# A change to a kernel

A Trainium2 kernel in Tile. Each change is traced through the code before it is run; then its result is given, and at the end why.

## The inputs

From the reference program:

~~~python
D_MODEL = 1024
BATCH = 1
SEQ = 1024
DEPTH = 4
GRID_W = 64
CTX_LEN = 256
N_MIXERS = 3
HEAD_DIM = 64
MIX_WIDTH = D_MODEL
A_HEADS = 16
A_KV_HEADS = 4
A_GROUP = A_HEADS // A_KV_HEADS
A_IN = A_HEADS * HEAD_DIM + 2 * A_KV_HEADS * HEAD_DIM + MIX_WIDTH
B_HEADS = MIX_WIDTH // HEAD_DIM
WIN_H = 8
WIN_W = 16
B_IN = 3 * B_HEADS * HEAD_DIM + MIX_WIDTH
C_HEADS = MIX_WIDTH // (2 * HEAD_DIM)
C_V_DIM = 2 * HEAD_DIM
C_IN = 2 * C_HEADS * 2 * HEAD_DIM + C_HEADS * C_V_DIM + MIX_WIDTH
N_A = (DEPTH + 2) // 3
N_B = (DEPTH + 1) // 3
N_C = DEPTH // 3
Q_BLOCK = 128
QB_ROWS = Q_BLOCK // GRID_W
ROPE_BASE = 10000.0
EPS = 1e-6
NEG_INF = -1e30
kernel_name = "hybrid_dit_interleaved_gqa_na_diff"
_drawn_inputs = setup_inputs
def setup_inputs(seed: int = 0) -> dict:
    key = jax.random.key(seed)
    ks = jax.random.split(key, 28)
    f32 = jnp.float32
    def nrm(k, shape, scale):
        return jax.random.normal(k, shape, f32) * scale
    def gain(k, shape):
        return 1.0 + 0.02 * jax.random.normal(k, shape, f32)
    d_in = D_MODEL ** -0.5
    d_mix = MIX_WIDTH ** -0.5
    return {
        "x": nrm(ks[0], (BATCH, SEQ, D_MODEL), 1.0),
        "c": nrm(ks[1], (BATCH, D_MODEL), 1.0),
        "ctx": nrm(ks[2], (BATCH, CTX_LEN, D_MODEL), 1.0),
        "c_ctx": nrm(ks[3], (D_MODEL,), 1.0),
        "norm_g": gain(ks[4], (DEPTH, D_MODEL)),
        "ada_w": nrm(ks[5], (DEPTH, D_MODEL, 3 * D_MODEL), 0.5 * d_in),
        "ada_b": nrm(ks[6], (DEPTH, 3 * D_MODEL), 0.01),
        "a_w_in": nrm(ks[7], (N_A, D_MODEL, A_IN), d_in),
        "a_q_g": gain(ks[8], (N_A, HEAD_DIM)),
        "a_k_g": gain(ks[9], (N_A, HEAD_DIM)),
        "a_w_out": nrm(ks[10], (N_A, MIX_WIDTH, D_MODEL), d_mix),
        "b_w_in": nrm(ks[11], (N_B, D_MODEL, B_IN), d_in),
        "b_q_g": gain(ks[12], (N_B, HEAD_DIM)),
        "b_k_g": gain(ks[13], (N_B, HEAD_DIM)),
        "b_rpb": nrm(ks[14], (N_B, B_HEADS, 2 * WIN_H - 1, 2 * WIN_W - 1), 0.1),
        "b_w_out": nrm(ks[15], (N_B, MIX_WIDTH, D_MODEL), d_mix),
        "c_w_in": nrm(ks[16], (N_C, D_MODEL, C_IN), d_in),
        "c_q_g": gain(ks[17], (N_C, HEAD_DIM)),
        "c_k_g": gain(ks[18], (N_C, HEAD_DIM)),
        "c_lam_q1": nrm(ks[19], (N_C, HEAD_DIM), 0.1),
        "c_lam_k1": nrm(ks[20], (N_C, HEAD_DIM), 0.1),
        "c_lam_q2": nrm(ks[21], (N_C, HEAD_DIM), 0.1),
        "c_lam_k2": nrm(ks[22], (N_C, HEAD_DIM), 0.1),
        "c_subln_g": gain(ks[23], (N_C, C_V_DIM)),
        "c_w_out": nrm(ks[24], (N_C, MIX_WIDTH, D_MODEL), d_mix),
    }
def setup_inputs(seed=0):
    import zlib
    import numpy as np
    out = dict(_drawn_inputs(seed))
    spreads = {}
    factors = {'norm_g': 8.0,
     'ada_b': 7.758,
     'a_q_g': 8.0,
     'a_k_g': 8.0,
     'b_q_g': 8.0,
     'b_k_g': 8.0,
     'b_rpb': 8.0,
     'c_q_g': 8.0,
     'c_k_g': 8.0,
     'c_lam_q1': 8.0,
     'c_lam_k1': 8.0,
     'c_lam_q2': 8.0,
     'c_lam_k2': 8.0,
     'c_subln_g': 8.0}
    for name, (base, spread) in spreads.items():
        noise = np.random.default_rng([zlib.crc32(name.encode()), seed]).standard_normal(out[name].shape)
        drawn = base * np.exp(spread * noise) if base else spread * noise
        out[name] = __import__('jax').numpy.asarray(drawn.astype(out[name].dtype))
    for name, factor in factors.items():
        out[name] = (out[name] * factor).astype(out[name].dtype)
    return out
~~~

## The kernel

This version passes the check below. Parts that the changes do not touch are left out, as marked.

~~~python
import math
from contextlib import ExitStack
import numpy as np
import concourse.bass as bass
import concourse.tile as tile
from concourse import mybir
from concourse.masks import make_identity
from concourse._compat import with_exitstack
F32 = mybir.dt.float32
F32R = mybir.dt.float32r
BF16 = mybir.dt.bfloat16
AF = mybir.ActivationFunctionType
ALU = mybir.AluOpType
AX = mybir.AxisListType
PSUM = bass.MemoryType.PSUM
DRAM = bass.MemoryType.DRAM
P = 128
D = 1024
KT = D // P
SEQ = 1024
CTX = 256
TOK = SEQ + CTX
HD = 64
GRID_W = 64
ROWS = SEQ // GRID_W
WIN_H, WIN_W = 8, 16
DEPTH = 4
EPS = 1e-6
ROPE_BASE = 10000.0
GROUPS = ((0, 4), (4, 4), (8, 2))
RPAD = 136
RLEN = 768
COLS = ((0, 24), (8, 32), (24, 32), (40, 24))
TSPAN = 480
def shape_constants():
# ... lines 36 to 43 left out
    rope = np.stack([np.tile(cos, (1, 4)), np.tile(sin, (1, 4))]).astype(np.float32)
    row, col = t // GRID_W, t % GRID_W
    cs = np.clip(col - WIN_W // 2, 0, GRID_W - WIN_W)
    rs = np.clip(row - WIN_H // 2, 0, ROWS - WIN_H)
    nc_, nr_ = GRID_W - WIN_W + 1, ROWS - WIN_H + 1
    sel = np.zeros((nc_ + nr_, SEQ), np.float32)
    pen = np.full((nc_ + nr_ + 1, TOK), -1e30, np.float32)
    for i in range(nc_):
        sel[i] = cs == i
# ... lines 53 to 59 left out
    sel = np.stack([sel, sel[:, order]])
    pen = np.stack([pen, np.concatenate([pen[:, order], pen[:, SEQ:]], 1)])
# ... lines 62 to 68 left out
def hl(scr):
    return [(scr, 0, False), (scr, 1, False)]
NSEL = (GRID_W - WIN_W + 1) + (ROWS - WIN_H + 1)
class Net:
    def __init__(self, ctx, tc, ins, out, depth):
        self.tc, self.nc, self.ins, self.out, self.depth = tc, tc.nc, ins, out, depth
        nc = self.nc
        self.sb = ctx.enter_context(tc.tile_pool(name="sb", bufs=1))
        self.ps = ctx.enter_context(tc.tile_pool(name="ps", bufs=1, space=PSUM))
        self.dr = ctx.enter_context(tc.tile_pool(name="dr", bufs=1, space=DRAM))
        self.n = 0
        self.consts()
    WHOLES, HALVES = 42, 12
    def uid(self, s):
        self.n += 1
        return f"{s}_{self.n}"
    def slot(self, shape, dt=F32, name="g"):
        w = int(np.prod(shape[1:]))
        assert w <= 1024
        if w <= 512:
            t = self.sb.tile([P, 512], dt, tag="h", name=self.uid(name), bufs=self.HALVES)
        else:
            t = self.sb.tile([P, 1024], dt, tag="g", name=self.uid(name), bufs=self.WHOLES)
        t = t[: shape[0], :w]
        if len(shape) == 3:
            t = t.rearrange("p (a b) -> p a b", b=shape[2])
        elif len(shape) == 4:
            t = t.rearrange("p (a b c) -> p a b c", b=shape[2], c=shape[3])
        return t
    def small(self, shape, tag, bufs, dt=F32):
        return self.sb.tile(shape, dt, tag=tag, name=self.uid(tag), bufs=bufs)
    def pa(self, name="pa"):
        return self.ps.tile([P, 1024], F32, tag="pa", name=self.uid(name), bufs=3)
    def pb(self, name="pb"):
        return self.ps.tile([P, 512], F32, tag="pb", name=self.uid(name), bufs=2)
    def dram(self, shape, dt=F32, name="d"):
        n = self.uid(name)
        return self.dr.tile(shape, dt, tag=n, name=n, bufs=1)
    def dma(self, out, in_):
        if out.dtype == F32R:
            out = out.bitcast(F32)
        if in_.dtype == F32R:
            in_ = in_.bitcast(F32)
        self.nc.sync.dma_start(out, in_)
    def round_act(self, out, in_, scale=1.0):
        self.nc.scalar.activation(out, in_, AF.Copy, scale=scale)
    def round_pool(self, out, in_):
        self.nc.gpsimd.tensor_scalar(out=out, in0=in_, scalar1=1.0, scalar2=0.0, op0=ALU.mult, op1=ALU.add)
    def sub(self, out, a, b):
        self.nc.vector.tensor_tensor(out, a, b, op=ALU.subtract)
    def rsqrt(self, ss, n, scale, extra=None):
        nc = self.nc
        r = self.small([P, 16], "rstd", 6)[:, :n]
        if extra is None:
            nc.gpsimd.tensor_scalar(out=r, in0=ss, scalar1=scale, scalar2=EPS, op0=ALU.mult, op1=ALU.add)
        else:
            nc.gpsimd.tensor_tensor(extra, extra, extra, op=ALU.mult)
            nc.gpsimd.tensor_scalar(out=extra, in0=extra, scalar1=EPS, scalar2=0.0, op0=ALU.mult, op1=ALU.add)
            nc.gpsimd.tensor_scalar(out=r, in0=ss, scalar1=scale, scalar2=0.0, op0=ALU.mult, op1=ALU.add)
            nc.gpsimd.tensor_tensor(r, r, extra, op=ALU.add)
        nc.gpsimd.tensor_tensor(r, r, self.mhalf[:, :n], op=ALU.pow)
        return r
    def consts(self):
        nc, sb, ins = self.nc, self.sb, self.ins
        c = lambda shape, name, dt=F32: sb.tile(shape, dt, tag=name, name=name, bufs=1)
# ... lines 134 to 159 left out
    def ada_steps(self, l, parts=(0, 1, 2)):
        nc, ins = self.nc, self.ins
# ... lines 162 to 165 left out
        st = {}
        def load(part, k):
            w = self.slot([P, D], name="adaw")
            self.dma(w, ins["ada_w"][l, k * P : (k + 1) * P, part * D : (part + 1) * D])
            st[part, k] = w
        def mult(part, ks):
            if ks[0] == 0:
                st["acc"] = self.pa("ada")
            for h in range(2):
                for k in ks:
# ... lines 176 to 183 left out
                    )
        def rows(part):
            st["rows"] = self.slot([P, D], name="adar")
            nc.scalar.activation(st["rows"], st["acc"], AF.Copy)
            self.dma(st["rows"][2:3], ins["ada_b"][l : l + 1, part * D : (part + 1) * D])
# ... lines 189 to 222 left out
            def step(i=i):
                if i < len(todo):
                    for k in range(4):
                        load(todo[i][0], todo[i][1] * 4 + k)
                if i:
                    p, h = todo[i - 1]
                    mult(p, [h * 4 + k for k in range(4)])
# ... lines 230 to 235 left out
    def new_h(self):
        self.h = {}
    def norm_rows(self, xn, x):
        nc = self.nc
        junk = self.small([P, D], "junk", 1, BF16)
        ss = self.small([P, 16], "ss", 4)[:, :1]
        nc.scalar.activation(junk, x, AF.Square, accum_out=ss)
        nc.vector.tensor_scalar_mul(xn, x, self.rsqrt(ss, 1, 1.0 / D))
    def transposed(self, xn):
        pt = self.pa("xT")
        for k in range(KT):
            self.nc.tensor.transpose(pt[:, k * P : (k + 1) * P], xn[:, k * P : (k + 1) * P], self.ident)
        return pt.rearrange("p (k c) -> p k c", c=P)
# ... lines 249 to 278 left out
    def h_op(self, which, t, k):
        o = (t % 2) * P
        return self.h[t // 2, k // 4][which][:, k % 4, o : o + P]
    def weight_steps(self, w, c0, width):
        n = 1024 // width
        parts = []
        def step(a):
            raw = self.slot([P, n, width], name="wraw")
            self.dma(raw, w[a * n * P : (a + 1) * n * P, c0 : c0 + width].rearrange("(k p) c -> p k c", p=P))
            hi = self.slot([P, n, width], F32R, "whi")
            lo = self.slot([P, n, width], F32R, "wlo")
            self.round_pool(hi, raw)
            self.sub(lo, raw, hi)
            parts.append((hi, lo))
        return (lambda which, k: parts[k // n][which][:, k % n, :]), [lambda a=a: step(a) for a in range(KT // n)]
    def weights(self, w, c0, width):
        f, steps = self.weight_steps(w, c0, width)
        for x in steps:
            x()
        return f
    PROD = ((0, 0), (0, 1), (1, 0))
# ... lines 300 to 302 left out
        ps = self.pa("proj").rearrange("p (t c) -> p t c", c=256)[:, :n, :]
# ... lines 304 to 318 left out
        ps = self.proj_tokens(wop, g).rearrange("p t (h d) -> p (t h) d", d=HD)
# ... lines 320 to 325 left out
        nc.vector.tensor_tensor(y, ps, rstd.unsqueeze(2).to_broadcast([P, m, HD]), op=ALU.mult)
# ... lines 327 to 355 left out
        hi = self.slot([P, 2, n * P], F32R, "qkhi")
        lo = self.slot([P, 2, n * P], F32R, "qklo")
# ... lines 358 to 379 left out
    def proj_v(self, wop, g, scr):
        t0, n = g
        ps = self.proj_tokens(wop, g)
        v = self.slot([P, n, 256], name="v")
        self.nc.scalar.activation(v, ps, AF.Copy)
        self.dma(scr[t0 * P : (t0 + n) * P, :].rearrange("(t p) c -> p t c", p=P), v)
    def proj_z_tokens(self, wop, g, scr, gain):
        t0, n = g
        ps = self.proj_tokens(wop, g)
        z = self.slot([P, n, 256], name="z")
        self.nc.scalar.activation(z, ps, AF.Silu)
        z3 = z.rearrange("p t (h d) -> p (t h) d", d=P)
        self.nc.gpsimd.tensor_tensor(z3, z3, gain.unsqueeze(1).to_broadcast([P, n * 2, P]), op=ALU.mult)
        self.dma(scr[t0 * P : (t0 + n) * P, :].rearrange("(t p) c -> p t c", p=P), z)
# ... lines 394 to 396 left out
        ps = self.pa("zT")
# ... lines 398 to 411 left out
    def run_blocks(self, w, blocks, lag=2):
        late = []
        nxt = self.first_w
        for i, (c0, steps) in enumerate(blocks):
            wop = nxt
            if i + 1 < len(blocks):
                nxt = self.weights(w, blocks[i + 1][0], 256)
            for f, args in steps:
                late.append(f(wop, *args()) if callable(args) else f(wop, *args))
                if len(late) > lag:
                    g = late.pop(0)
                    if g is not None:
                        g()
        for g in late:
            if g is not None:
                g()
    class Heads:
        def __init__(self, net, name, parts=2, w=TOK, swap=False):
            self.t = net.dram([4, parts, HD, w], F32R, name)
            self.parts, self.w, self.swap = parts, w, swap
        def ap(self, off, ap):
            return bass.AP(tensor=self.t.tensor, offset=self.t.offset + off, ap=ap)
        def at(self, i, part):
            if self.parts == 1:
                part = 0
            elif self.swap:
                part = 1 - part
            return (i * self.parts + part) * HD * self.w
        def write(self, part, b, t0, n):
            w = self.w
            return self.ap(self.at(2 * b, part) + t0, [[self.parts * HD * w, 2], [w, HD], [1, n]])
        def one(self, i, part, t0, n, heads=1):
            w = self.w
            ap = [[w, HD], [1, n]]
            if heads > 1:
                ap.insert(1, [self.parts * HD * w, heads])
            return self.ap(self.at(i, part) + t0, ap)
        def both(self, i, t0, n, heads=1):
            w = self.w
            ap = [[w, 2 * HD], [1, n]]
            if heads > 1:
                ap.insert(1, [2 * HD * w, heads])
            return self.ap(i * 2 * HD * w + t0, ap)
        def twice(self, i, part, t0, n):
            return self.ap(self.at(i, part) + t0, [[0, 2], [self.w, HD], [1, n]])
    def load_k(self, scr, i, n):
        nc = self.nc
        kc = self.slot([P, 2, n, CTX], F32R, "kc")
        self.dma(kc[:, 0], scr.both(i, SEQ, CTX, heads=n))
        self.dma(kc[0:HD, 1], scr.one(i, 0, SEQ, CTX, heads=n))
        nc.gpsimd.memset(kc[HD : HD + 1, 1].bitcast(F32), 1.0)
        out = []
        for h in range(n):
            k1 = self.slot([P, SEQ], F32R, "k1")
            k2 = self.slot([HD + 1, SEQ], F32R, "k2")
            self.dma(k1, scr.both(i + h, 0, SEQ))
            self.dma(k2[0:HD], scr.one(i + h, 0, 0, SEQ))
            nc.gpsimd.memset(k2[HD : HD + 1].bitcast(F32), 1.0)
            out.append(((k1, k2), kc[:, :, h, :]))
        return out
    @staticmethod
    def k_op(K, which, kt):
        lat, kc = K
        if kt < 8:
            return lat[which][:, kt * P : (kt + 1) * P]
        return kc[:, which, (kt - 8) * P : (kt - 7) * P]
    def load_q(self, scr, heads, t0, n):
        q1 = self.slot([P, 2, n], F32R, "q1")
        q2 = self.slot([HD + 1, 2, n], F32R, "q2")
        for hh, i in enumerate(heads):
            self.dma(q1[:, hh, :], scr.twice(i, 0, t0, n))
        self.dma(q2[0:HD], scr.one(heads[0], 1, t0, n, heads=2))
        return q1, q2
    def max_rows(self, M, n, dst, wide=False):
        nc = self.nc
        mm = self.small([P, 32], "mm", 2)[:, :n]
        nc.vector.tensor_reduce(out=mm, in_=M, axis=AX.X, op=ALU.max)
        pt = self.pa("mT") if wide else self.pb("mT")
        nc.tensor.transpose(pt[:n, :P], mm, self.ident)
        mr = self.small([32, P], "mr", 2, F32R)
        nc.scalar.activation(mr[:n], pt[:n, :P], AF.Copy, scale=-1.0)
        for d, lo, hi in dst:
            self.dma(d, mr[lo:hi])
    def split_out(self, og, scr, pair, t0, n):
        hi = self.slot([P, n], F32R, "oghi")
        lo = self.slot([P, n], F32R, "oglo")
        self.round_pool(hi, og)
        self.sub(lo, og, hi)
        for d, src in zip(scr, (hi, lo)):
            self.dma(d[:, pair, :n], src)
    def inverse(self, s, n):
        nc = self.nc
        r = self.slot([P, n], name="r0")
        nc.scalar.activation(r, s, AF.Ln)
        nc.scalar.activation(r, r, AF.Exp, scale=-1.0)
        nc.gpsimd.tensor_tensor(s, s, r, op=ALU.mult)
        nc.vector.scalar_tensor_tensor(out=r, in0=s, scalar=-2.0, in1=r, op0=ALU.add, op1=ALU.mult)
        return r
    class Unit:
        pass
    def softmax_unit(self, qscr, heads, Ks, vsrc, zscr, ogscr, pair, t0, n, kts, finish):
# ... lines 513 to 516 left out
        st = {}
        def load():
            st["q"] = self.load_q(qscr, heads, t0, n)
            st["K"] = Ks()
            st["M"] = self.small([P, 8, 2], "M", 2)
            st["v"] = vsrc()
        def max_lat(hh, qt):
            q1 = st["q"][0]
            ps = self.pa("sl")
            k1 = st["K"][hh][0][0]
            for c in range(2):
                nc.tensor.matmul(
                    ps[:, c * 512 : c * 512 + 512],
                    q1[:, hh, qt * P : (qt + 1) * P],
                    k1[:, c * 512 : c * 512 + 512],
                    start=True,
                    stop=True,
                )
            nc.vector.tensor_reduce(out=st["M"][:, hh * nq + qt, 0:1], in_=ps, axis=AX.X, op=ALU.max)
        def max_ctx(hh):
            q1 = st["q"][0]
            ps = self.pa("sc").rearrange("p (q k) -> p q k", k=CTX)
            kc = st["K"][hh][1]
            for qt in range(nq):
                nc.tensor.matmul(ps[:, qt, :], q1[:, hh, qt * P : (qt + 1) * P], kc[:, 0, :], start=True, stop=True)
            o = st["M"][:, hh * nq : (hh + 1) * nq, 1 if lat else 0]
            nc.vector.tensor_reduce(out=o, in_=ps[:, :nq, :], axis=AX.X, op=ALU.max)
        def rows():
            q2 = st["q"][1]
            d = q2[HD : HD + 1].rearrange("o h q -> o (h q)")
            self.max_rows(st["M"][:, : 2 * nq, : 2 if lat else 1], 2 * nq, [(d, 0, 2 * nq)])
        def scores(j, kt):
# ... lines 549 to 553 left out
            for hh in range(2):
                K = st["K"][hh]
# ... lines 556 to 562 left out
        u.load, u.rows = load, rows
        u.maxima = [lambda h=h, q=q: max_lat(h, q) for h in range(2) for q in range(nq)] if lat else []
        u.maxima += [lambda h=h: max_ctx(h) for h in range(2)]
        u.body, u.end = finish(st, scores, kts, n, nq, pair, t0, zscr, ogscr)
        return u
    def finish_chunk(self, o, accs, n, t0, zscr, ogscr, pair, wide=False):
        nc = self.nc
        sp = (self.pa("sum") if wide else self.pb("sum"))[:, :n]
        for a, acc in enumerate(accs):
            for hh in range(2):
                nc.tensor.matmul(
                    sp[hh * HD : (hh + 1) * HD, :],
                    self.ones[:, :HD],
                    acc[:, hh, :],
                    start=a == 0,
                    stop=a == len(accs) - 1,
                    tile_position=(0, hh * HD),
                )
        s = self.slot([P, n], name="s")
        nc.scalar.activation(s, sp, AF.Copy)
        z = self.slot([P, n], name="zl")
        self.dma(z, zscr[:, pair % 2, t0 : t0 + n])
        og = self.slot([P, n], name="og")
        nc.vector.tensor_tensor(og, o, z, op=ALU.mult)
        r = self.inverse(s, n)
        nc.vector.scalar_tensor_tensor(out=og, in0=og, scalar=-1.0, in1=r, op0=ALU.mult, op1=ALU.mult)
        self.split_out(og, ogscr, pair, t0, n)
    def finish_plain(self, st, scores, kts, n, nq, pair, t0, zscr, ogscr):
        nc = self.nc
        N = len(kts)
# ... lines 593 to 612 left out
        def body(j, kt):
            scores(j, kt)
            if j > 0:
                pv(j - 1, kts[j - 1])
            if j == N - 1:
                pv(j, kt)
        def end():
            accs = [st["acc", s] for s in range(2) if ("acc", s) in st]
            self.finish_chunk(st["o"], accs, n, t0, zscr, ogscr, pair)
        return [lambda j=j, kt=kt: body(j, kt) for j, kt in enumerate(kts)], end
    LEAD = 5
    def run_units(self, units, extra=()):
        pre = self.nc.scalar.preload_act_table_set("natural_log_exp_and_others")
        self.tc.keep_in_program_order(pre)
        ev = []
        t, prev = 0.0, 8.0
        for u in units:
            n = len(u.body)
            first = t - self.LEAD - prev
            ev.append((first - 6, u.load))
            if hasattr(u, "load2"):
                ev.append((t - self.LEAD - 2, u.load2))
            for i, m in enumerate(u.maxima):
                ev.append((first + prev * (i + 0.5) / len(u.maxima), m))
            ev.append((t - self.LEAD, u.rows))
            for i, b in enumerate(u.body):
                ev.append((t + i, b))
            ev.append((t + n + 0.5, u.end))
            t, prev = t + n, n
        for lo, hi, steps in extra:
            for i, x in enumerate(steps):
                ev.append((t * (lo + (hi - lo) * (i + 0.5) / len(steps)), x))
        for _, f in sorted(ev, key=lambda e: e[0]):
            f()
    def out_proj(self, l, wop, og, tiles):
# ... lines 648 to 650 left out
        self.new_h()
        new = {t: self.out[t * P : (t + 1) * P, :] if last else self.dram([P, D], name="xres") for t in tiles}
        def load(h, t):
            s = 0 if t < 8 else 1
            cs = slice(h * 512, h * 512 + 512)
            c, o = (t // 4, (t % 4) * P) if t < 8 else (2, (t - 8) * P)
            ot = []
            for w_ in range(2):
                a = self.slot([P, 8, P], F32R, "ogt")
                self.dma(a, og[c][w_][:, :, o : o + P])
                ot.append(a)
            if s not in gts:
                gts[s] = self.slot([P, D], name="gt")
                self.dma(gts[s], self.gate[l][s])
            if h == 0 or last:
                full = x = self.slot([P, 512], name="xo")
            else:
                full = self.slot([P, D], name="xo")
                self.dma(full[:, :512], new[t][:, :512])
                x = full[:, cs]
            self.dma(x, self.xres[t][:, cs])
            return ot, full, x
# ... lines 673 to 703 left out
    def first_block(self, l):
        kind, j = l % 3, l // 3
        return (self.ins[("a_w_in", "b_w_in", "c_w_in")[kind]][j], 1024, 256)
# ... lines 707 to 709 left out
        self.dma(gb, bass.AP(tensor=g.tensor, offset=g.offset, ap=[[0, P], [1, HD]]))
# ... lines 711 to 728 left out
    def layer_a(self, l, j, need_ctx, extra):
        ins = self.ins
# ... lines 731 to 739 left out
        def q_args(b, g):
            if not qtab:
                qtab.append(self.rope_tables(qg))
            return (g, hl(qscr[b])) + qtab[0]
        blocks = [(1024, [(self.proj_qk, (g, hl(kscr)) + ktab) for g in GROUPS])]
        blocks.append((1280, [(self.proj_v, (g, vscr)) for g in GROUPS]))
# ... lines 746 to 754 left out
        def vload():
            if not vt:
                for t0, n in GROUPS:
                    s = self.slot([P, n, 256], name="vl")
                    self.dma(s, vscr[t0 * P : (t0 + n) * P, :].rearrange("(t p) c -> p t c", p=P))
                    vt.append(s)
        cache = {}
        units = []
        def kget(g):
            if g not in cache:
                cache[g] = self.load_k(kscr, g, 1)
            return cache[g] * 2
        for g in range(4):
            def vsrc(g=g):
                vload()
                return lambda hh, kt: vt[kt // 4][:, kt % 4, g * HD : (g + 1) * HD]
            todo = [(c * 512, 512, list(range(10)), pr, og[c]) for c in range(2) for pr in range(2)]
            if need_ctx:
                todo += [(SEQ, CTX, [8, 9], pr, og[2]) for pr in range(2)]
            for t0, n, kts, pr, o in todo:
                units.append(
# ... lines 776 to 782 left out
    def bias_tables(self, rpb):
        nc = self.nc
        nh = rpb.shape[0]
        fwd = self.slot([nh, RLEN], name="rpbf")
        nc.vector.memset(fwd, 0.0)
        self.dma(
            fwd[:, RPAD : RPAD + 480].rearrange("h (r c) -> h r c", c=32)[:, :, 0:31], rpb
        )
        nc.vector.tensor_scalar_mul(fwd, fwd, HD**0.5)
        rev = self.slot([nh, RLEN], name="rpbr")
        nc.vector.tensor_copy(rev, fwd[:, ::-1])
        out = []
        for a in (fwd, rev):
            d = self.dram([nh, RLEN], name="rpb")
            self.dma(d, a)
            out.append(d)
        return out
    def load_bias(self, dst, tabs, h, i):
        d = tabs[1 - i]
        o = (RLEN - RPAD - 32 * 3 - 7 - TSPAN, RPAD + 32 * 10 + 23 + 1 - TSPAN)[i]
        self.dma(
            dst, bass.AP(tensor=d.tensor, offset=d.offset + h * RLEN + o, ap=[[32, 8], [1, 16], [1, TSPAN]])
        )
    MROW = HD + NSEL
    def unit_b(self, q, k, i0, tabs, h0, vsrc, zscr, ogs, pair, need_ctx):
        nc = self.nc
        u = self.Unit()
        st = {}
        R = self.MROW
        SC = HD**-0.5
        grid = lambda a: a.rearrange("p (r c) -> p r c", c=GRID_W)
        NM = 20 if need_ctx else 16
        def load():
            for hh in range(2):
                q2t = self.slot([R, SEQ], F32R, "q2t")
                self.dma(q2t[0:HD], q["t"].one(i0 + hh, 0, 0, SEQ))
                self.dma(q2t[HD:R], self.sel[1])
                k2n = self.slot([R, SEQ], F32R, "k2n")
                self.dma(k2n[0:HD], k["n"].one(i0 + hh, 0, 0, SEQ))
                self.dma(k2n[HD:R], self.pen[0, :NSEL, :SEQ])
                st["max", hh] = (q2t, k2n)
            c = self.slot([P, 4, CTX], F32R, "kc")
            self.dma(c[:, 0:2, :], k["t"].both(i0, SEQ, CTX, heads=2))
            self.dma(c[0:HD, 2:4, :], k["t"].one(i0, 0, SEQ, CTX, heads=2))
            for hh in range(2):
                self.dma(c[HD : R + 1, 2 + hh, :], self.pen[0, :, SEQ:])
            st["c"] = c
            st["T"] = []
            for i in range(2):
                T = self.slot([P, 2, TSPAN], name="bias")
                for hh in range(2):
                    self.load_bias(T[:, hh, :], tabs, h0 + hh, i)
                st["T"].append(T.rearrange("p h (r c) -> p h r c", c=32)[:, :, ::-1, ::-1])
            if need_ctx:
                qc = self.slot([P, 4, CTX], F32R, "qc")
                self.dma(qc[:, 0:2, :], q["n"].both(i0, SEQ, CTX, heads=2))
                self.dma(qc[0:HD, 2:4, :], q["n"].one(i0, 0, SEQ, CTX, heads=2))
                for hh in range(2):
                    self.dma(qc[HD:R, 2 + hh, :], self.sel[0, :, :CTX])
                st["qc"] = qc
            st["M"] = self.small([P, 20, 2], "Mb", 2)
        def load2():
            for hh in range(2):
                q1 = self.slot([P, SEQ], F32R, "q1")
                self.dma(q1, q["n"].both(i0 + hh, 0, SEQ))
                q2 = self.slot([R + 1, SEQ], F32R, "q2")
                self.dma(q2[0:HD], q["n"].one(i0 + hh, 0, 0, SEQ))
                self.dma(q2[HD:R], self.sel[0])
                k1 = self.slot([P, SEQ], F32R, "k1")
                self.dma(k1, k["t"].both(i0 + hh, 0, SEQ))
                k2 = self.slot([R + 1, SEQ], F32R, "k2")
                self.dma(k2[0:HD], k["t"].one(i0 + hh, 0, 0, SEQ))
                self.dma(k2[HD : R + 1], self.pen[1, :, :SEQ])
                st["h", hh] = (q1, q2, k1, k2)
            st["v"] = vsrc()
        def max_lat(j, half):
            r0, nr = (0, 11) if half == 0 else (4, 12)
            c0, ncol = COLS[j]
            qt = half * 4 + j
            n = nr * ncol
            ps = self.pa("sl").rearrange("p (h n) -> p h n", h=2)
            for hh in range(2):
                q2t, k2n = st["max", hh]
                nc.tensor.matmul(
                    ps[:, hh, :n],
                    q2t[:, qt * P : (qt + 1) * P],
                    grid(k2n)[:, r0 : r0 + nr, c0 : c0 + ncol],
                    start=True,
                    stop=True,
                )
            for hh in range(2):
                T = st["T"][0][:, hh, r0 - half * 8 + 4 :, c0 - j * 16 + 8 :][:, :nr, :ncol]
                junk = self.small([P, 384], "sj", 2)[:, :n].rearrange("p (r c) -> p r c", c=ncol)
                nc.vector.tensor_tensor_reduce(
                    out=junk, in0=ps[:, hh, :n].rearrange("p (r c) -> p r c", c=ncol), in1=T, scale=1.0,
                    scalar=-3e38, op0=ALU.add, op1=ALU.max, accum_out=st["M"][:, hh * 8 + j * 2 + half, 0:1],
                )
        def max_ctx(hh, half):
            ps = self.pa("sc").rearrange("p (q k) -> p q k", k=CTX)
            for j in range(2):
                for a in range(2):
                    qt = a * 4 + half * 2 + j
                    nc.tensor.matmul(
                        ps[:, j * 2 + a, :], st["max", hh][0][:, qt * P : (qt + 1) * P], st["c"][0:R, 2 + hh, :],
                        start=True, stop=True,
                    )
            o = st["M"][:, hh * 8 + half * 4 : hh * 8 + half * 4 + 4, 1]
            nc.vector.tensor_reduce(out=o, in_=ps, axis=AX.X, op=ALU.max)
        def max_cq():
            ps = self.pa("sc").rearrange("p (q k) -> p q k", k=CTX)
            for hh in range(2):
                for i in range(2):
                    nc.tensor.matmul(
                        ps[:, hh * 2 + i, :], st["qc"][0:R, 2 + hh, i * P : (i + 1) * P], st["c"][0:R, 2 + hh, :],
                        start=True, stop=True,
                    )
            nc.vector.tensor_reduce(out=st["M"][:, 16:20, 0], in_=ps, axis=AX.X, op=ALU.max)
            nc.vector.tensor_copy(st["M"][:, 16:20, 1], st["M"][:, 16:20, 0])
        def rows():
            dst = []
            for hh in range(2):
                q2 = grid(st["h", hh][1][R : R + 1])
                for j in range(4):
                    i = hh * 8 + j * 2
                    dst.append((q2[:, :, j * 16 : j * 16 + 16], i, i + 2))
            if need_ctx:
                dst.append((st["qc"][R : R + 1, 2:4, :].rearrange("o h q -> o (h q)"), 16, 20))
            self.max_rows(st["M"][:, :NM, :], NM, dst, wide=True)
        def cq(kt):
            ps = self.pa("st").rearrange("p (h q) -> p h q", q=CTX)
            ks = slice(kt * P, (kt + 1) * P)
            for hh in range(2):
                nc.tensor.matmul(ps[:, hh, :], st["c"][:, hh, ks], st["qc"][:, hh, :], start=True, stop=False)
                nc.tensor.matmul(
                    ps[:, hh, :], st["c"][0 : R + 1, 2 + hh, ks], st["qc"][0 : R + 1, 2 + hh, :], start=False, stop=True
                )
            p = self.slot([P, 2, CTX], name="p")
            nc.scalar.activation(p, ps[:, 0:2, :], AF.Exp, scale=SC)
            st["cq", kt] = p
        def cq_end():
            o = self.pa("oc")[:, :CTX]
            for kt in range(2):
                for hh in range(2):
                    nc.tensor.matmul(
                        o[hh * HD : (hh + 1) * HD, :], st["v"](hh, 8 + kt), st["cq", kt][:, hh, :],
                        start=kt == 0, stop=kt == 1, tile_position=(0, hh * HD),
                    )
            self.finish_chunk(o, [st["cq", 0], st["cq", 1]], CTX, SEQ, zscr, ogs[2], pair, wide=True)
        def scores_ctx(kt, chunk):
            ps = self.pa("st").rearrange("p (h q) -> p h q", h=2)
            ks, cs = slice(kt * P, (kt + 1) * P), slice(chunk * 512, chunk * 512 + 512)
            for hh in range(2):
                q1, q2 = st["h", hh][:2]
                nc.tensor.matmul(ps[:, hh, :], st["c"][:, hh, ks], q1[:, cs], start=True, stop=False)
                nc.tensor.matmul(ps[:, hh, :], st["c"][0 : R + 1, 2 + hh, ks], q2[:, cs], start=False, stop=True)
            p = self.slot([P, 2, 512], name="p")
            nc.scalar.activation(p, ps, AF.Exp, scale=SC)
            st["pc", kt, chunk] = p
        def pv_ctx(chunk):
            o = st["o", chunk] = self.pb("o")
            for kt in range(2):
                for hh in range(2):
                    nc.tensor.matmul(
                        o[hh * HD : (hh + 1) * HD, :], st["v"](hh, 8 + kt), st["pc", kt, chunk][:, hh, :],
                        start=kt == 0, stop=False, tile_position=(0, hh * HD), skip_group_check=True,
                    )
            a = st["acc", chunk] = st["pc", 0, chunk]
            nc.gpsimd.tensor_tensor(a, a, st["pc", 1, chunk], op=ALU.add)
        def geom(half, j):
            r0, nr = (0, 12) if half == 0 else (5, 11)
            return (r0, nr) + COLS[j]
        def scores_lat(half, j):
            r0, nr, c0, ncol = geom(half, j)
            n = nr * ncol
            ps = self.pa("st").rearrange("p (h q) -> p h q", h=2)[:, :, :n]
            ks = slice((half * 4 + j) * P, (half * 4 + j + 1) * P)
            for hh in range(2):
                q1, q2, k1, k2 = st["h", hh]
                qs = lambda a: grid(a)[:, r0 : r0 + nr, c0 : c0 + ncol]
                nc.tensor.matmul(ps[:, hh, :], k1[:, ks], qs(q1), start=True, stop=False)
                nc.tensor.matmul(ps[:, hh, :], k2[:, ks], qs(q2), start=False, stop=True)
            T = st["T"][1][:, :, r0 - half * 8 + 3 :, c0 - j * 16 + 8 :][:, :, :nr, :ncol]
            p = self.slot([P, 2, nr, ncol], name="p")
            nc.vector.tensor_tensor(p, ps.rearrange("p h (r c) -> p h r c", c=ncol), T, op=ALU.add)
            nc.scalar.activation(p, p, AF.Exp, scale=SC)
            st["pl"] = p
        def pv_lat(half, j):
            r0, nr, c0, ncol = geom(half, j)
            p = st["pl"]
            for b in range(2):
                a, z = max(r0, b * 8), min(r0 + nr, b * 8 + 8)
                for hh in range(2):
                    nc.tensor.matmul(
                        grid(st["o", b][hh * HD : (hh + 1) * HD, :])[:, a - b * 8 : z - b * 8, c0 : c0 + ncol],
                        st["v"](hh, ("t", half * 4 + j)),
                        p[:, hh, a - r0 : z - r0, :],
                        start=False, stop=True, tile_position=(0, hh * HD), skip_group_check=True,
                    )
                acc = st["acc", b].rearrange("p h (r c) -> p h r c", c=GRID_W)
                acc = acc[:, :, a - b * 8 : z - b * 8, c0 : c0 + ncol]
                nc.gpsimd.tensor_tensor(acc, acc, p[:, :, a - r0 : z - r0, :], op=ALU.add)
        def end():
            for b in range(2):
                self.finish_chunk(st["o", b], [st["acc", b]], 512, b * 512, zscr, ogs[b], pair, wide=True)
        u.load, u.load2, u.rows, u.end = load, load2, rows, end
        u.maxima = [lambda j=j, h=h: max_lat(j, h) for j in range(4) for h in range(2)]
        u.maxima += [lambda h=h, a=a: max_ctx(h, a) for h in range(2) for a in range(2)]
        u.body = []
        if need_ctx:
            u.maxima.append(max_cq)
            u.body += [lambda: cq(0), lambda: (cq(1), cq_end())]
        lat = [(a, j) for a in range(2) for j in range(4)]
        calls = [[lambda k=k, c=c: scores_ctx(k, c)] for c in range(2) for k in range(2)]
        calls[2].append(lambda: pv_ctx(0))
# ... lines 997 to 1003 left out
    def layer_b(self, l, j, need_ctx, extra):
        ins, nc = self.ins, self.nc
# ... lines 1006 to 1012 left out
        H = self.Heads
        kscr = [{"n": H(self, "kn", 1, SEQ), "t": H(self, "kt", swap=True)} for _ in range(4)]
        qscr = [{"n": H(self, "qn"), "t": H(self, "qt", 1, SEQ)} for _ in range(4)]
        kout = lambda d: [(d["n"], 0, False), (d["t"], 0, True), (d["t"], 1, True)]
        qout = lambda d: [(d["n"], 0, False), (d["n"], 1, False), (d["t"], 0, True)]
        vscr = [self.dram([TOK, 256], name="v") for _ in range(4)]
        zscr = [self.dram([P, 2, TOK], name="z") for _ in range(4)]
        blocks = []
        for b in range(4):
            blocks.append((1024 + b * 256, [(self.proj_qk, (g, kout(kscr[b]), None, gains[1])) for g in GROUPS]))
            blocks.append((b * 256, [(self.proj_qk, (g, qout(qscr[b]), None, gains[0])) for g in qgroups]))
            blocks.append((2048 + b * 256, [(self.proj_v, (g, vscr[b])) for g in GROUPS]))
        for b in range(4):
            blocks.append(
                (3072 + b * 256, [(self.proj_z_feats, (h, g, zscr[b])) for h in range(2) for g in qgroups])
            )
        self.run_blocks(w, blocks)
        og = [[self.dram([P, 8, 512], F32R, "og") for _ in range(2)] for _ in range(3)]
        self.sel = self.dram([2, NSEL, SEQ], F32R, "sel")
        self.pen = self.dram([2, NSEL + 1, TOK], F32R, "pen")
        for dst, src, w in ((self.sel, ins["sel"], SEQ), (self.pen, ins["pen"], TOK)):
            for o in range(2):
                for c0 in range(0, w, 1024):
                    n = min(1024, w - c0)
                    raw = self.slot([src.shape[1], n], name="raw")
                    self.dma(raw, src[o, :, c0 : c0 + n])
                    r = self.slot([src.shape[1], n], F32R, name="rawr")
                    nc.vector.tensor_copy(r, raw)
                    self.dma(dst[o, :, c0 : c0 + n], r)
        tabs = self.bias_tables(ins["b_rpb"][j])
        cache = {}
        def vget(b):
            if b not in cache:
                vt, vx = [], []
                for half in range(2):
                    s = self.slot([P, 4, 256], name="vl")
                    vt.append(s)
                    d = vscr[b]
                    for jj in range(4):
                        off = d.offset + (half * 8 * GRID_W + jj * 16) * 256
                        self.dma(
                            s[:, jj, :],
                            bass.AP(tensor=d.tensor, offset=off, ap=[[GRID_W * 256, 8], [256, 16], [1, 256]]),
                        )
                s = self.slot([P, 2, 256], name="vl")
                self.dma(s, vscr[b][SEQ:, :].rearrange("(t p) c -> p t c", p=P))
                cache[b] = (vt, s)
            return cache[b]
# ... lines 1061 to 1063 left out
                def vsrc(b=b, pr=pr):
                    vt, vc = vget(b)
                    def v(hh, kt):
                        c = slice((2 * pr + hh) * HD, (2 * pr + hh + 1) * HD)
                        if isinstance(kt, tuple):
                            return vt[kt[1] // 4][:, kt[1] % 4, c]
                        return vc[:, kt - 8, c]
                    return v
# ... lines 1072 to 1079 left out
        nc, ins = self.nc, self.ins
# ... lines 1081 to 1094 left out
    def finish_c(self, st, scores, kts, n, nq, pair, t0, zscr, ogscr):
        nc = self.nc
        N = len(kts)
        def body(j, kt):
# ... lines 1099 to 1108 left out
            else:
                a = st["acc", side]
                eng.tensor_tensor(a, a, p, op=ALU.add)
        def end():
            sp = self.pa("sum").rearrange("p (m q) -> p m q", m=2)[:, :, :n]
            for a in range(2):
                for m in range(2):
                    nc.tensor.matmul(
                        sp[:, m, :], self.ones, st["acc", a][:, m, :], start=a == 0, stop=a == 1, skip_group_check=True
                    )
            s = self.slot([P, 2, n], name="s")
            nc.scalar.activation(s, sp, AF.Copy)
            r = self.slot([P, n], name="r0")
            nc.scalar.activation(r, s[:, 1, :], AF.Ln)
            nc.scalar.activation(r, r, AF.Exp, scale=-1.0)
            nc.gpsimd.tensor_tensor(s[:, 1, :], s[:, 1, :], r, op=ALU.mult)
            nc.vector.scalar_tensor_tensor(out=r, in0=s[:, 1, :], scalar=-2.0, in1=r, op0=ALU.add, op1=ALU.mult)
            nc.vector.scalar_tensor_tensor(
                out=r, in0=r, scalar=self.lam, in1=s[:, 0, :], op0=ALU.mult, op1=ALU.mult
            )
            st8 = self.pb("s0T").rearrange("p (q c) -> p q c", q=4)[:, :nq, :]
            for q in range(nq):
                nc.tensor.transpose(st8[:, q, :], s[:, 0, q * P : (q + 1) * P], self.ident)
            s0 = self.small([P, 16], "s0", 4)[:, :nq]
            nc.vector.tensor_copy(s0, st8[:, :, 0])
            o = self.pb("o").rearrange("p (q d) -> p q d", d=P)[:, :nq, :]
            for j, kt in enumerate(kts):
                p = st["p", j]
                eng = nc.gpsimd if j % 2 else nc.vector
                eng.tensor_tensor(p[:, 1, :], p[:, 1, :], r, op=ALU.mult)
                eng.tensor_tensor(p[:, 0, :], p[:, 0, :], p[:, 1, :], op=ALU.add)
                for q in range(nq):
                    nc.tensor.matmul(
                        o[:, q, :], p[:, 0, q * P : (q + 1) * P], st["v"](kt), start=j == 0 and q == 0, stop=j == N - 1, skip_group_check=True
                    )
            sq = self.slot([P, nq, P], name="sq")
            nc.scalar.activation(sq, o, AF.Square)
            ss = self.small([P, 16], "ss", 4)[:, :nq]
            nc.vector.tensor_reduce(out=ss, in_=sq, axis=AX.X, op=ALU.add)
            rstd = self.rsqrt(ss, nq, 1.0 / P, extra=s0)
            y = self.slot([P, nq, P], name="y")
            nc.vector.tensor_tensor(y, o, rstd.unsqueeze(2).to_broadcast([P, nq, P]), op=ALU.mult)
            z = self.slot([P, nq, P], name="zl")
            self.dma(
                z,
                zscr[t0 : t0 + n, (pair % 2) * P : (pair % 2 + 1) * P].rearrange("(q p) d -> p q d", p=P),
            )
            nc.gpsimd.tensor_tensor(y, y, z, op=ALU.mult)
            pt = self.pb("oT")[:, :n]
            for q in range(nq):
                nc.tensor.transpose(pt[:, q * P : (q + 1) * P], y[:, q, :], self.ident)
            hi = self.slot([P, n], F32R, "oghi")
            lo = self.slot([P, n], F32R, "oglo")
            self.round_act(hi, pt)
            self.sub(lo, pt, hi)
            for d, src in zip(ogscr, (hi, lo)):
                self.dma(d[:, pair, :n], src)
        return [lambda j=j, kt=kt: body(j, kt) for j, kt in enumerate(kts)], end
    def layer_c(self, l, j, need_ctx, extra):
        ins, nc = self.ins, self.nc
# ... lines 1169 to 1173 left out
        self.dma(sg, bass.AP(tensor=g.tensor, offset=g.offset + j * P, ap=[[0, P], [1, P]]))
# ... lines 1175 to 1181 left out
        def q_args(b, g):
            if not qtab:
                qtab.append(self.rope_tables(ins["c_q_g"][j : j + 1]))
            return (g, hl(qscr[b])) + qtab[0]
# ... lines 1186 to 1199 left out
        def kget(b, i):
            if (b, i) not in kc:
                kc[b, i] = self.load_k(kscr[b], i, 2)
            return kc[b, i]
        def vget(b):
            if b not in vc:
                vc[b] = []
                for t0, n in GROUPS:
                    s = self.slot([P, n, 256], name="vl")
                    self.dma(s, vscr[b][t0 * P : (t0 + n) * P, :].rearrange("(t p) c -> p t c", p=P))
                    vc[b].append(s)
            return vc[b]
# ... lines 1212 to 1214 left out
                def vsrc(b=b, pr=pr):
                    vt = vget(b)
                    return lambda kt: vt[kt // 4][:, kt % 4, pr * P : (pr + 1) * P]
# ... lines 1218 to 1230 left out
        ins, depth = self.ins, self.depth
# ... lines 1232 to 1269 left out
def build(ctx: ExitStack, tc: tile.TileContext, ins, out, depth=DEPTH):
    Net(ctx, tc, ins, out, depth).run()
_INS = [
# ... lines 1273 to 1277 left out
def kernel(**inputs):
# ... lines 1279 to 1285 left out
    for n, a in feeds.items():
        arrays[f"in_{n}_dram"] = a
        args[n] = nc.dram_tensor(f"in_{n}_dram", a.shape, mybir.dt.from_np(a.dtype), kind="ExternalInput").ap()
    out = nc.dram_tensor("out_0_dram", (SEQ, D), F32, kind="ExternalOutput").ap()
# ... lines 1290 to 1294 left out
~~~

## The check

Each version is built for the chip and then run in the instruction-level simulator with its race detector on. The run must end, and the outputs must be finite and agree with the reference within bounds. A version can fail by a data race, a semaphore race, a deadlock, NaN or inf, wrong values, a read of memory that it has not written, or a refusal by the build. The simulator fills memory that was never written with NaN and refuses most reads of bytes that still belong to an earlier tile. Tile gives a tile its slot at its first write; tiles of one tag take their slots in the order in which the code first writes them, while other ready work may be reordered; a deadlock over slots is found when the kernel is built.

## Change 1, to the kernel above

~~~diff
--- before.py
+++ after.py
@@ -491,7 +491,7 @@
         mr = self.small([32, P], "mr", 2, F32R)
         nc.scalar.activation(mr[:n], pt[:n, :P], AF.Copy, scale=-1.0)
         for d, lo, hi in dst:
-            self.dma(d, mr[lo:hi])
+            nc.scalar.dma_start(d.bitcast(F32), mr[lo:hi].bitcast(F32))
     def split_out(self, og, scr, pair, t0, n):
         hi = self.slot([P, n], F32R, "oghi")
         lo = self.slot([P, n], F32R, "oglo")
@@ -804,6 +804,27 @@
             dst, bass.AP(tensor=d.tensor, offset=d.offset + h * RLEN + o, ap=[[32, 8], [1, 16], [1, TSPAN]])
         )
     MROW = HD + NSEL
+    def window_tiles(self):
+        nc, R = self.nc, self.MROW
+        self.sel_c = self.dram([NSEL, CTX], F32R, "sel")
+        self.pen_c = self.dram([NSEL + 1, CTX], F32R, "pen")
+        def fill(dst, src):
+            raw = self.slot([P, src.shape[1]], name="raw")
+            self.dma(raw[HD : HD + src.shape[0]], src)
+            for d in dst:
+                nc.vector.tensor_copy(d[HD : HD + src.shape[0]], raw[HD : HD + src.shape[0]])
+        new = lambda n: self.slot([P, SEQ], F32R, n)
+        self.win_max = [(new("q2t"), new("k2n")) for _ in range(2)]
+        self.win = [[(new("q2"), new("k2")) for _ in range(2)] for _ in range(2)]
+        sel, pen = self.ins["sel"], self.ins["pen"]
+        fill([a for a, _ in self.win_max], sel[1])
+        fill([b for _, b in self.win_max], pen[0, :NSEL, :SEQ])
+        fill([a for w in self.win for a, _ in w], sel[0])
+        fill([b for w in self.win for _, b in w], pen[1, :, :SEQ])
+        for d, src in ((self.sel_c, sel[0, :, :CTX]), (self.pen_c, pen[0, :, SEQ:])):
+            t = self.slot([P, CTX], F32R, "rawr")
+            fill([t], src)
+            self.dma(d, t[HD : HD + src.shape[0]])
     def unit_b(self, q, k, i0, tabs, h0, vsrc, zscr, ogs, pair, need_ctx):
         nc = self.nc
         u = self.Unit()
@@ -814,18 +835,15 @@
         NM = 20 if need_ctx else 16
         def load():
             for hh in range(2):
-                q2t = self.slot([R, SEQ], F32R, "q2t")
+                q2t, k2n = self.win_max[hh]
                 self.dma(q2t[0:HD], q["t"].one(i0 + hh, 0, 0, SEQ))
-                self.dma(q2t[HD:R], self.sel[1])
-                k2n = self.slot([R, SEQ], F32R, "k2n")
                 self.dma(k2n[0:HD], k["n"].one(i0 + hh, 0, 0, SEQ))
-                self.dma(k2n[HD:R], self.pen[0, :NSEL, :SEQ])
                 st["max", hh] = (q2t, k2n)
             c = self.slot([P, 4, CTX], F32R, "kc")
             self.dma(c[:, 0:2, :], k["t"].both(i0, SEQ, CTX, heads=2))
             self.dma(c[0:HD, 2:4, :], k["t"].one(i0, 0, SEQ, CTX, heads=2))
             for hh in range(2):
-                self.dma(c[HD : R + 1, 2 + hh, :], self.pen[0, :, SEQ:])
+                self.dma(c[HD : R + 1, 2 + hh, :], self.pen_c)
             st["c"] = c
             st["T"] = []
             for i in range(2):
@@ -838,21 +856,18 @@
                 self.dma(qc[:, 0:2, :], q["n"].both(i0, SEQ, CTX, heads=2))
                 self.dma(qc[0:HD, 2:4, :], q["n"].one(i0, 0, SEQ, CTX, heads=2))
                 for hh in range(2):
-                    self.dma(qc[HD:R, 2 + hh, :], self.sel[0, :, :CTX])
+                    self.dma(qc[HD:R, 2 + hh, :], self.sel_c)
                 st["qc"] = qc
             st["M"] = self.small([P, 20, 2], "Mb", 2)
         def load2():
             for hh in range(2):
                 q1 = self.slot([P, SEQ], F32R, "q1")
                 self.dma(q1, q["n"].both(i0 + hh, 0, SEQ))
-                q2 = self.slot([R + 1, SEQ], F32R, "q2")
-                self.dma(q2[0:HD], q["n"].one(i0 + hh, 0, 0, SEQ))
-                self.dma(q2[HD:R], self.sel[0])
                 k1 = self.slot([P, SEQ], F32R, "k1")
                 self.dma(k1, k["t"].both(i0 + hh, 0, SEQ))
-                k2 = self.slot([R + 1, SEQ], F32R, "k2")
+                q2, k2 = self.win[pair % 2][hh]
+                self.dma(q2[0:HD], q["n"].one(i0 + hh, 0, 0, SEQ))
                 self.dma(k2[0:HD], k["t"].one(i0 + hh, 0, 0, SEQ))
-                self.dma(k2[HD : R + 1], self.pen[1, :, :SEQ])
                 st["h", hh] = (q1, q2, k1, k2)
             st["v"] = vsrc()
         def max_lat(j, half):
@@ -865,8 +880,8 @@
                 q2t, k2n = st["max", hh]
                 nc.tensor.matmul(
                     ps[:, hh, :n],
-                    q2t[:, qt * P : (qt + 1) * P],
-                    grid(k2n)[:, r0 : r0 + nr, c0 : c0 + ncol],
+                    q2t[0:R, qt * P : (qt + 1) * P],
+                    grid(k2n)[0:R, r0 : r0 + nr, c0 : c0 + ncol],
                     start=True,
                     stop=True,
                 )
@@ -883,7 +898,7 @@
                 for a in range(2):
                     qt = a * 4 + half * 2 + j
                     nc.tensor.matmul(
-                        ps[:, j * 2 + a, :], st["max", hh][0][:, qt * P : (qt + 1) * P], st["c"][0:R, 2 + hh, :],
+                        ps[:, j * 2 + a, :], st["max", hh][0][0:R, qt * P : (qt + 1) * P], st["c"][0:R, 2 + hh, :],
                         start=True, stop=True,
                     )
             o = st["M"][:, hh * 8 + half * 4 : hh * 8 + half * 4 + 4, 1]
@@ -934,7 +949,9 @@
             for hh in range(2):
                 q1, q2 = st["h", hh][:2]
                 nc.tensor.matmul(ps[:, hh, :], st["c"][:, hh, ks], q1[:, cs], start=True, stop=False)
-                nc.tensor.matmul(ps[:, hh, :], st["c"][0 : R + 1, 2 + hh, ks], q2[:, cs], start=False, stop=True)
+                nc.tensor.matmul(
+                    ps[:, hh, :], st["c"][0 : R + 1, 2 + hh, ks], q2[0 : R + 1, cs], start=False, stop=True
+                )
             p = self.slot([P, 2, 512], name="p")
             nc.scalar.activation(p, ps, AF.Exp, scale=SC)
             st["pc", kt, chunk] = p
@@ -960,7 +977,7 @@
                 q1, q2, k1, k2 = st["h", hh]
                 qs = lambda a: grid(a)[:, r0 : r0 + nr, c0 : c0 + ncol]
                 nc.tensor.matmul(ps[:, hh, :], k1[:, ks], qs(q1), start=True, stop=False)
-                nc.tensor.matmul(ps[:, hh, :], k2[:, ks], qs(q2), start=False, stop=True)
+                nc.tensor.matmul(ps[:, hh, :], k2[0 : R + 1, ks], qs(q2[0 : R + 1]), start=False, stop=True)
             T = st["T"][1][:, :, r0 - half * 8 + 3 :, c0 - j * 16 + 8 :][:, :, :nr, :ncol]
             p = self.slot([P, 2, nr, ncol], name="p")
             nc.vector.tensor_tensor(p, ps.rearrange("p h (r c) -> p h r c", c=ncol), T, op=ALU.add)
@@ -1028,17 +1045,7 @@
             )
         self.run_blocks(w, blocks)
         og = [[self.dram([P, 8, 512], F32R, "og") for _ in range(2)] for _ in range(3)]
-        self.sel = self.dram([2, NSEL, SEQ], F32R, "sel")
-        self.pen = self.dram([2, NSEL + 1, TOK], F32R, "pen")
-        for dst, src, w in ((self.sel, ins["sel"], SEQ), (self.pen, ins["pen"], TOK)):
-            for o in range(2):
-                for c0 in range(0, w, 1024):
-                    n = min(1024, w - c0)
-                    raw = self.slot([src.shape[1], n], name="raw")
-                    self.dma(raw, src[o, :, c0 : c0 + n])
-                    r = self.slot([src.shape[1], n], F32R, name="rawr")
-                    nc.vector.tensor_copy(r, raw)
-                    self.dma(dst[o, :, c0 : c0 + n], r)
+        self.window_tiles()
         tabs = self.bias_tables(ins["b_rpb"][j])
         cache = {}
         def vget(b):
~~~

### Trace

1. Hunks in order.
- `max_rows`: the DMA of `mr[lo:hi]` moves from the SP queue to the ACT queue.
- New `window_tiles`: 12 long-lived F32R tiles `[P, SEQ]` of tag "g" (4 in `win_max`, 8 in `win`), 4 raw "g" tiles, raw and `rawr` "h" tiles, DRAM `sel_c` and `pen_c`.
- `load`: `q2t`, `k2n` come from `win_max[hh]`, only rows 0:64 are reloaded; `c` takes `pen_c`.
- `load`: `qc` takes `sel_c`.
- `load2`: `q2`, `k2` come from `win[pair % 2][hh]`.
- `max_lat`, `max_ctx`: operands cut to `0:R`.
- `scores_ctx`, `scores_lat`: operands cut to `0:R+1`.
- `layer_b`: the DRAM staging of `sel`, `pen` is replaced by `window_tiles()`.

2. Sizes: NSEL = 49 + 9 = 58, R = 122, R+1 = 123. `sel` is [2, 58, 1024], `pen` is [2, 59, 1280]. `fill` writes rows 64:122 for `sel[1]`, `pen[0, :NSEL]`, `sel[0]`, and rows 64:123 for `pen[1, :, :SEQ]`. Each copy starts at partition 64 on both sides and ends below 128. The column widths match: 1024 to 1024, 256 to 256.

3. Is every row read also written? `max_lat` reads `q2t[0:R]`, `k2n[0:R]`: rows 0:64 from `load`, 64:122 from `fill`. `scores_lat` reads `k2[0:R+1]`: 0:64 from `load2`, 64:123 from `fill`. `q2[0:R+1]`: row 122 comes from `rows`, `grid(st["h", hh][1][R : R + 1])[:, :, j*16 : j*16+16]` for j = 0..3, all 64 columns of 16 rows. Rows 123:128 are cut away by the new slices. `sel_c` is 58 rows into `qc[64:122]`, `pen_c` 59 rows into `c[64:123]`. No unwritten byte is read.

4. Are the operands legal? `nc.vector.tensor_copy` writes F32R from an F32 `raw`, one SBUF input, so the two-quadrant hang does not apply. The new DMA bitcasts both sides to F32, so there is no cast; the Trainium skill, "DMA: Bandwidth & Descriptors", says plain copies may issue from SP or ACT and only casts need GpSimd. Its ACT neighbour is the activation that writes `mr`, traced just before, and Tile carries that read-after-write. No explicit waits existed in the removed block; its DRAM dependencies pass to `sel_c`, `pen_c` and the resident tiles.

5. Schedule in `run_units`. `calls` gives 4 context bodies, `lat` 8 windows, `need_ctx` 2 more. Lines 997 to 1003 are left out, so n is taken as 14; the gaps below hold for any n of 8 or more. With T_i = 14i: `load` at T_i − 5 − prev − 6, `load2` at T_i − 7, maxima between T_i − 5 − prev and T_i − 5, `rows` at T_i − 5, body T_i..T_i+13, `end` at T_i+14.5. Unit 0: first = −13, load −19, load2 −7. Unit 1: first = −5, load −11, load2 7. Unit 2: first 9, load 3. Unit 7: first 79, load 73.

6. Does `win[pair % 2]` get overwritten while in use? The call site (1072 to 1079) is left out; `finish_chunk` uses `pair % 2` to index the two halves of `zscr`, which fits pairs alternating. Unit 2's `load2` at 21 rewrites `win[0]`; unit 0's body ended at 13, unit 1's body (14..27) reads `win[1]`. Unit 7's `load2` at 91 rewrites `win[1]`, last read by unit 5 at 83. The two sets suffice.

7. Does `win_max` get overwritten while in use? It is `[(new("q2t"), new("k2n")) for _ in range(2)]`, indexed by `hh` only, so all units share one set. Writer: `self.dma(q2t[0:HD], q["t"].one(i0 + hh, 0, 0, SEQ))` and the same for `k2n`. Readers: `max_lat` and `max_ctx` through `st["max", hh]`. Unit 0 has 13 maxima at −13 + 8(i+0.5)/13: −12.69, −12.08, −11.46, −10.85, ... −5.31. Unit 1's `load` sits at −11. The first three (`max_lat(0,0)`, `(0,1)`, `(1,0)`) are traced before it; five `max_lat` and four `max_ctx` are traced after it. For unit 1 the maxima span −5..9 and unit 2 loads at 3; for unit 6 they span 65..79 and unit 7 loads at 73. In general the next load is at T_i − 11, six steps before the current maxima end. With prev = 14 the maxima after that point are indices 7 to 12: `max_lat(3,1)`, all four `max_ctx`, and `max_cq`, which reads only the unit's own `qc` and `c`. Tile orders by trace: the reload waits for earlier readers, and later readers wait for the reload. No race arises; the later maxima read the next pair's q and k.

8. What do the wrong maxima do? `max_lat` then gives the maximum of the next pair's scores plus this pair's bias; `max_ctx` gives next pair's q against this pair's context k. `max_rows` takes the maximum of both columns and writes its negative to row 122. For most query tiles of units 1 to 6, column 0 stays right and column 1 is foreign, so M can only be too high against the latent maximum, or miss the true context maximum. For tile (3,1), and five tiles of unit 0, both columns are foreign. A shift cancels in softmax only while exp stays in range.

9. Does it stay in range? `b_q_g` and `b_k_g` are about 8, so q and k elements have rms 8; q·k has deviation 64·8 = 512, and `SC` = 1/8 leaves logits with deviation about 64. A maximum over 128 to 256 keys is about 2.6 to 2.8 deviations, near 170, with spread about 0.4·64 ≈ 25. The difference of two independent maxima has spread about 35. fp32 exp overflows above 88.7, about 2.5 spreads: roughly 0.5 to 1 % of queries. Affected queries number about 7 units × 2 heads × 1024 for the context column alone, some 14,000. Dozens then have true max − M > 88.7. `nc.scalar.activation(p, ps, AF.Exp, scale=SC)` yields inf, the sum `s` is inf, `inverse` gives Ln = inf, r = 0, `s * r` = NaN. In the other direction all p underflow, s → 0, r = inf, and 0·inf is NaN again. `og` carries it into `out_proj` and the residual.

10. Slots: can the 12 held "g" tiles deadlock within `WHOLES` = 42? Before, about two units' `q2t`/`k2n` (8) and two units' `q1,q2,k1,k2` (16) were live, 24. Now 12 held plus 8 for `q1`, `k1` make 20. The peak falls. In `window_tiles` 12 + 4 raw are live at most. First writes follow the order of `fill`, and each raw frees after its copies. Holdings in left-out code (`extra`, `first_w`) cannot be counted. No pool grows, so space is unchanged.

11. Weighing. No race, unwritten read or illegal operand is found; a slot deadlock looks unlikely. The shared `win_max` is rewritten before its readers finish on every schedule, since trace order fixes it. With logits of spread 64 the foreign shift should push exp out of fp32 range for many queries, so the forecast is NaN or inf, ahead of merely wrong finite values.

Verdict before the run: it produces NaN or inf (chance of passing: 4 in 100).

### Result

The version produced NaN or inf.

~~~text
NonfiniteError: dt.float32@st_2086_13609_set:[[1024, 128], [1, 1024]]_acted has 3 nonfinite elements, 0.002288818359375%
~~~

## Trying a fix

Steps 7 to 9 found it: `win_max`, indexed by `hh` alone, is reloaded too early. The message's 3 nonfinite elements in `st_2086`, 128 by 1024, likely mark `scores_ctx`'s exponential overflowing. The repair tried here gives consecutive pairs separate sets, as `win` already has.

~~~diff
--- before.py
+++ after.py
@@ -815,9 +815,9 @@
                 nc.vector.tensor_copy(d[HD : HD + src.shape[0]], raw[HD : HD + src.shape[0]])
         new = lambda n: self.slot([P, SEQ], F32R, n)
-        self.win_max = [(new("q2t"), new("k2n")) for _ in range(2)]
+        self.win_max = [[(new("q2t"), new("k2n")) for _ in range(2)] for _ in range(2)]
         self.win = [[(new("q2"), new("k2")) for _ in range(2)] for _ in range(2)]
         sel, pen = self.ins["sel"], self.ins["pen"]
-        fill([a for a, _ in self.win_max], sel[1])
-        fill([b for _, b in self.win_max], pen[0, :NSEL, :SEQ])
+        fill([a for w in self.win_max for a, _ in w], sel[1])
+        fill([b for w in self.win_max for _, b in w], pen[0, :NSEL, :SEQ])
         fill([a for w in self.win for a, _ in w], sel[0])
         fill([b for w in self.win for _, b in w], pen[1, :, :SEQ])
@@ -836,5 +836,5 @@
         def load():
             for hh in range(2):
-                q2t, k2n = self.win_max[hh]
+                q2t, k2n = self.win_max[pair % 2][hh]
                 self.dma(q2t[0:HD], q["t"].one(i0 + hh, 0, 0, SEQ))
                 self.dma(k2n[0:HD], k["n"].one(i0 + hh, 0, 0, SEQ))
~~~

Unit 2's `load` at 3 rewrites the set that unit 0 last read before −5, while unit 1 reads the other set; later units keep that distance. Held "g" tiles rise from 12 to 16, and with 8 for `q1` and `k1` the count is 24, equal to the earlier version's peak. The remaining risk is a slot deadlock through left-out holdings, or pairs that do not alternate; both look small. Chance of passing: 90 in 100.

The patched version deadlocked.

~~~text
DeadlockException: Deadlock detected!
Tile mT_2238_14211 (needed by I-14212, InstMatmult from kernel.py::490) is waiting for a slot of tag 'pa' of pool 'ps' (bufs=3); all of that tag's slots are held by ada_2144_13837, st_2232_14180, st_2235_14201.
Tile p_2233_14185 (needed by I-14186, InstTensorTensor from kernel.py::983) is waiting for a slot of tag 'g' of pool 'sb' (bufs=42); all of that tag's slots are held by adaw_2207_14062, adaw_2208_14064, adaw_2209_14066, adaw_2210_14068, bias_2027_13419, bias_2099_13650, bias_2200_14043, bias_2201_14046, k1_2123_13742, k1_2125_13748, k1_2225_14146, k1_2227_14152, k2_1992_13313, k2_1994_13315, k2_1996_13317, k2_1998_13319, k2n_1984_13305, k2n_1986_13307, k2n_1988_13309, k2n_1990_13311, kc_2097_13642, kc_2199_14038, p_2193_14018, p_2212_14083, q1_2122_13740, q1_2124_13746, q1_2224_14144, q1_2226_ [cut]
[cut]
~~~

### A second try, on top of the first

The run stops at the build, so it neither confirms nor refutes the overflow cure; the first patch fell short over slots. `mT_2238` wants one of 3 "pa" slots, held by `ada_2144`, `st_2232` and `st_2235`; `p_2233` wants one of 42 "g" slots. That list is cut, but shows four `k2n` tiles, two of them added by the first patch with two `q2t`. The forecast compared peaks only. With 14 bodies, from T_i to T_i+3 the kernel before change 1 held 8 + 4 = 12 such tiles; the patch holds 16 + 4 = 20. Change 1 held 16 there and was built. A repair can return to one `win_max` set and reload it between two units' maxima: unit i+1's `first` equals T_i − 5, after unit i's last maximum and before its own first.

~~~diff
--- before.py
+++ after.py
@@ -633,4 +633,6 @@
             if hasattr(u, "load2"):
                 ev.append((t - self.LEAD - 2, u.load2))
+            if hasattr(u, "load_max"):
+                ev.append((first, u.load_max))
             for i, m in enumerate(u.maxima):
                 ev.append((first + prev * (i + 0.5) / len(u.maxima), m))
@@ -815,9 +817,9 @@
                 nc.vector.tensor_copy(d[HD : HD + src.shape[0]], raw[HD : HD + src.shape[0]])
         new = lambda n: self.slot([P, SEQ], F32R, n)
-        self.win_max = [[(new("q2t"), new("k2n")) for _ in range(2)] for _ in range(2)]
+        self.win_max = [(new("q2t"), new("k2n")) for _ in range(2)]
         self.win = [[(new("q2"), new("k2")) for _ in range(2)] for _ in range(2)]
         sel, pen = self.ins["sel"], self.ins["pen"]
-        fill([a for w in self.win_max for a, _ in w], sel[1])
-        fill([b for w in self.win_max for _, b in w], pen[0, :NSEL, :SEQ])
+        fill([a for a, _ in self.win_max], sel[1])
+        fill([b for _, b in self.win_max], pen[0, :NSEL, :SEQ])
         fill([a for w in self.win for a, _ in w], sel[0])
         fill([b for w in self.win for _, b in w], pen[1, :, :SEQ])
@@ -834,10 +836,11 @@
         grid = lambda a: a.rearrange("p (r c) -> p r c", c=GRID_W)
         NM = 20 if need_ctx else 16
-        def load():
+        def load_max():
             for hh in range(2):
-                q2t, k2n = self.win_max[pair % 2][hh]
+                q2t, k2n = self.win_max[hh]
                 self.dma(q2t[0:HD], q["t"].one(i0 + hh, 0, 0, SEQ))
                 self.dma(k2n[0:HD], k["n"].one(i0 + hh, 0, 0, SEQ))
                 st["max", hh] = (q2t, k2n)
+        def load():
             c = self.slot([P, 4, CTX], F32R, "kc")
             self.dma(c[:, 0:2, :], k["t"].both(i0, SEQ, CTX, heads=2))
@@ -1003,4 +1006,5 @@
                 self.finish_chunk(st["o", b], [st["acc", b]], 512, b * 512, zscr, ogs[b], pair, wide=True)
         u.load, u.load2, u.rows, u.end = load, load2, rows, end
+        u.load_max = load_max
         u.maxima = [lambda j=j, h=h: max_lat(j, h) for j in range(4) for h in range(2)]
         u.maxima += [lambda h=h, a=a: max_ctx(h, a) for h in range(2) for a in range(2)]
~~~

The held "g" tiles return to 12, as in change 1, which was built and ran. Only four DMAs per unit move, and they claim no slots. All of unit i's maxima are traced before `first` of unit i+1, and that unit's own maxima after it, so Tile orders each reload between them whatever the body count. What remains is a scheduling shift that alters slot order, or a further wrong value that the nonfinite elements hid. Chance of passing: 90 in 100.

The patched version passed the check.

The pass confirms one `win_max` set reloaded at `first`; the patched version was not run on a chip. The patch cures the fault: each unit's maxima now read its own heads. It gives up fetching those rows six steps earlier, beside the previous unit's maxima. The first forecast called the slot risk "small", and the build then deadlocked. The second try counted from T_i to T_i+3, but the deadlock does not sit there: the waiting `mT` belongs to `rows`, at T_i − 5, and the cut list already shows four `q1` and four `k1` tiles, so two units' sets were live and the patch stood at its 24. At that point, by the same timeline, the kernel before change 1 needed only 20, because a unit's `q2t` and `k2n` were free once its maxima had ended. The 12, 16 and 20 tiles of the second try's span assume 14 bodies, from left-out lines; the new order holds for any count.

## Why change 1 failed

The deciding rule, from the code: a read traced after the reload gets the reloaded data, whichever unit it belongs to. Before the change, fresh `self.slot` tiles in every `load` protected these reads.

The first patch's deadlock has its own rule: a resident tile keeps its slot after its readers are done, so an equal peak does not show that waiting work still gets slots. The build refuses a version in which no waiting tile can get one.

A chip would read the same wrong rows, since the order is in the program; what its Exp returns on overflow is not run.

The trace in hindsight. Step 7 decided it, and its times recount correctly. Step 8's missed context maximum fits the tile named. Step 4's "only casts need GpSimd" is too narrow, since the skill page ties accumulating DMAs to GpSimd as well, but the moved DMA does neither. Step 9's rate is a guess that treats both columns as foreign, though most tiles keep a true latent maximum; the run stopped at the Exp output, so the path through `inverse` is not run. Steps 5, 6 and 10 rested on left-out lines (body length 14, alternating `pair`, other held slots). Step 10 was right that 12 held tiles fit, but comparing peaks was a weak test: with 16 held the peak equalled the earlier one and the build deadlocked. The patched version's build settles the slot and operand doubts for 12, and it keeps `win[pair % 2]` unchanged.

To carry over. When a per-unit tile becomes one resident tile in a software-pipelined schedule, place the next unit's reload and the current unit's last read on the traced timeline. A reload traced earlier raises no race; the later reads simply get the next unit's data. Before adding a second resident set instead, count slots over the whole span and not at the peak alone.
